# A change to a kernel

A Trainium2 kernel in raw Bass. Each change is traced through the code before it is run; then its result is given, and at the end why.

## The inputs

From the reference program:

~~~python
D_MODEL = 1024
BATCH = 1
SEQ = 512
DEPTH = 2
N_BRANCHES = 4
BRANCH_WIDTH = D_MODEL // 4
HEAD_DIM = 64
N_HEADS = BRANCH_WIDTH // HEAD_DIM
HGRN_CHUNK = 64
IDX_HEADS = 8
IDX_DIM = 32
TOPK_MAX = 256
Q_BLOCK = 128
ROPE_THETA = 10000.0
RWKV_W_LORA = 32
RWKV_A_LORA = 32
RWKV_V_LORA = 32
RWKV_G_LORA = 64
RWKV_COLS = 3 * BRANCH_WIDTH + RWKV_W_LORA + RWKV_A_LORA + RWKV_G_LORA
D_FF = 4 * D_MODEL
NORM_EPS = 1e-6
RWKV_GN_EPS = 64e-5
MASK_VALUE = -1e30
COL_SIZES = (
    BRANCH_WIDTH, BRANCH_WIDTH, BRANCH_WIDTH, BRANCH_WIDTH,
    BRANCH_WIDTH, BRANCH_WIDTH, BRANCH_WIDTH,
    IDX_HEADS * IDX_DIM, IDX_DIM, IDX_HEADS,
    RWKV_COLS,
    BRANCH_WIDTH, BRANCH_WIDTH, BRANCH_WIDTH, N_HEADS,
    N_BRANCHES * D_MODEL,
)
IN_COLS = sum(COL_SIZES)
kernel_name = 'hybrid_gated_hgrn2_dsa_rwkv7_fox'
F32 = jnp.float32
_drawn_inputs = setup_inputs
def setup_inputs(seed: int = 0) -> dict:
    key = jax.random.key(seed)
    ks = jax.random.split(key, 32)
    W = BRANCH_WIDTH
    def nrm(k, shape, scale):
        return scale * jax.random.normal(k, shape, F32)
    def gain(k, n):
        return 1.0 + nrm(k, (DEPTH, n), 0.02)
    return {
        'x': nrm(ks[0], (BATCH, SEQ, D_MODEL), 1.0),
        'norm_mix_pre': gain(ks[1], D_MODEL),
        'norm_mix_post': gain(ks[2], D_MODEL),
        'norm_mlp_pre': gain(ks[3], D_MODEL),
        'norm_mlp_post': gain(ks[4], D_MODEL),
        'w_in': nrm(ks[5], (DEPTH, D_MODEL, IN_COLS), D_MODEL ** -0.5),
        'w_branch': nrm(ks[6], (DEPTH, N_BRANCHES, W, D_MODEL), W ** -0.5),
        'w_out': nrm(ks[7], (DEPTH, D_MODEL, D_MODEL), D_MODEL ** -0.5),
        'hgrn_lb_logits': nrm(ks[8], (DEPTH, W), 1.0),
        'hgrn_norm_w': gain(ks[9], HEAD_DIM),
        'fox_f_bias': 2.0 + nrm(ks[10], (DEPTH, N_HEADS), 0.5),
        'rwkv_mu': jax.random.uniform(ks[11], (DEPTH, RWKV_COLS), F32),
        'rwkv_w0': -3.0 + nrm(ks[12], (DEPTH, W), 1.0),
        'rwkv_w2': nrm(ks[13], (DEPTH, RWKV_W_LORA, W), 0.5 * RWKV_W_LORA ** -0.5),
        'rwkv_a0': nrm(ks[14], (DEPTH, W), 0.5),
        'rwkv_a2': nrm(ks[15], (DEPTH, RWKV_A_LORA, W), RWKV_A_LORA ** -0.5),
        'rwkv_g2': nrm(ks[16], (DEPTH, RWKV_G_LORA, W), RWKV_G_LORA ** -0.5),
        'rwkv_k_k': 0.85 + nrm(ks[17], (DEPTH, W), 0.05),
        'rwkv_k_a': 1.0 + nrm(ks[18], (DEPTH, W), 0.05),
        'rwkv_r_k': nrm(ks[19], (DEPTH, N_HEADS, HEAD_DIM), 0.1),
        'rwkv_ln_w': gain(ks[20], W),
        'rwkv_ln_b': nrm(ks[21], (DEPTH, W), 0.02),
        'rwkv_v0': nrm(ks[22], (DEPTH - 1, W), 0.5),
        'rwkv_v1': nrm(ks[23], (DEPTH - 1, W, RWKV_V_LORA), W ** -0.5),
        'rwkv_v2': nrm(ks[24], (DEPTH - 1, RWKV_V_LORA, W), RWKV_V_LORA ** -0.5),
        'w_up': nrm(ks[25], (DEPTH, D_MODEL, D_FF), D_MODEL ** -0.5),
        'w_down': nrm(ks[26], (DEPTH, D_FF, D_MODEL), D_FF ** -0.5),
    }
def setup_inputs(seed=0):
    import zlib
    import numpy as np
    out = dict(_drawn_inputs(seed))
    spreads = {}
    factors = {'norm_mlp_pre': 2.72,
     'norm_mlp_post': 2.907,
     'hgrn_norm_w': 13.517,
     'rwkv_ln_w': 19.107,
     'rwkv_ln_b': 18.539,
     'norm_mix_post': 2.749,
     'fox_f_bias': 5.521,
     'rwkv_r_k': 4.058}
    for name, (base, spread) in spreads.items():
        noise = np.random.default_rng([zlib.crc32(name.encode()), seed]).standard_normal(out[name].shape)
        drawn = base * np.exp(spread * noise) if base else spread * noise
        out[name] = jnp.asarray(drawn.astype(out[name].dtype))
    for name, factor in factors.items():
        out[name] = (out[name] * factor).astype(out[name].dtype)
    return out
~~~

## The kernel

This version passes the check below. Parts that the changes do not touch are left out, as marked.

~~~python
import numpy as np
import concourse.bass as bass
from concourse import mybir
from contextlib import ExitStack
LAYERS, T, D = 2, 512, 1024
P = 128
KT = D // P
W = D // 4
HD = 64
H = W // HD
NT = T // P
FT = W // P
IH, IDIM, TOPK = 8, 32, min(256, T // 4)
# ... lines 14 to 19 left out
HT = T // 2
HALF = [slice(n * HT, (n + 1) * HT) for n in range(2)]
# ... lines 22 to 26 left out
SM_IK, SM_F, SM_IW = 0, 32, 64
# ... lines 28 to 78 left out
    at = 0
    def place(key, steps, limit):
        nonlocal at
        at = max(at, min(at + steps, END[INDEX[limit]]))
# ... lines 83 to 86 left out
        at = max(at, end)
# ... lines 88 to 150 left out
CC, _n = {}, 0
for name, n in (("ones", P), ("eps", 1), ("ident", P), ("blk", P), ("roth", P), ("roti", P), ("rep", P), ("reprot", P),
                ("cneg", P), ("slt", P), ("sle", P), ("sgt", P), ("sel", H), ("seg", T)):
    CC[name] = _n
# ... lines 155 to 158 left out
def constants():
# ... lines 160 to 176 left out
    sel = np.zeros((P, H))
# ... lines 178 to 194 left out
class Signal:
    def __init__(self, handle, name, per_layer):
        self.handle, self.name, self.per_layer, self.count = handle, name, per_layer, 0
    def at(self, layer, k):
        return self.handle, layer * self.per_layer + k
    def up(self, times=1):
        self.count += times
        return self.handle, 1
def trunk_kernel(nc, x_in, wproj, wmerge, wrest, par_in, con_in, mask_in, rope_in, out):
# ... lines 204 to 206 left out
    MUL, ADD, SUB = ALU.mult, ALU.add, ALU.subtract
    ctx = ExitStack()
    with ctx:
        def sb(name, shape, dt=f32):
            return ctx.enter_context(nc.sbuf_tensor(name, shape, dt))
        signals = []
        def signal(name, per_layer):
            signals.append(Signal(ctx.enter_context(nc.semaphore(name)), name, per_layer))
            return signals[-1]
        x = sb("x", [P, KT, T])
        hn = [sb(f"hn_{n}", [P, KT, T], f32r) for n in ("hi", "lo")]
        y = [sb(f"y_{n}", [P, 2, FT, T], f32r) for n in ("hi", "lo")]
        whi = sb("w_hi", [P, SLOTS, CH], f32r)
        wlo0 = nc.sbuf_base
        wraw = sb("w_raw", [P, SLOTS, CH])
        assert nc.sbuf_base == wlo0 + SLOTS * CH * 4
        wlo = nc.alloc_sbuf_tensor_at("w_lo", [P, SLOTS, CH], f32r, offset=wlo0)
# ... lines 224 to 228 left out
        slab0 = nc.sbuf_base
        slab = sb("slab", [P, 20, FT * T])
        assert nc.sbuf_base == slab0 + 20 * FT * T * 4
        wx = [nc.alloc_sbuf_tensor_at(f"wx_{n}", [P, 2, CH], dt, offset=slab0 + i * FT * T * 4)
# ... lines 233 to 242 stand in the diff
        rstd = sb("rstd", [P, T])
        small = sb("small", [P, T])
        iw = sb("iw", [P, NT, IH])
        st = sb("st", [P, FT, HD])
        lb = sb("lb", [P, 2, FT])
        col = sb("col", [P, 8, 8])
        rstd_t = sb("rstd_t", [P, NT])
        npre = sb("next_pre", [P, KT])
        v1st = sb("v1st", [P, FT, T])
        ps = [ctx.enter_context(nc.psum_tensor(f"bank{i}", [P, 512], f32)) for i in range(8)]
        def S(i, half=None):
            v = slab[:, i, :].rearrange("p (t n) -> p t n", t=FT)
            return v if half is None else v[:, half, :]
        def C(name, lo=0, hi=P, n=P):
            return con[lo:hi, CC[name]:CC[name] + n]
        def pcol(name, i=0, lo=0, hi=P):
            return par[lo:hi, PC[name] + i:PC[name] + i + 1]
        def gain_col(name, m):
            return npre[:, m:m + 1] if name == "npre" else pcol(name, m)
        def heads(ap):
            return ap.rearrange("p (h t) -> p h t", h=H)
        def over_heads(ap):
            return ap[:, None, :].to_broadcast([P, H, P])
# ... lines 266 to 269 left out
        def level_half(side, k, n, half):
            m = (side * len(LEVELS) + k) * P
            v = halves(msk[:, m:m + P], n, half)
            return v[:, None, :, :].to_broadcast([P, H, P // (2 * n), n])
        def level(side, k):
            m = (side * len(LEVELS) + k) * P
# ... lines 276 to 282 left out
        v2w = par[0:32, NPAR + 320:NPAR + 576]
        once = ctx.enter_context(nc.semaphore("tables_loaded"))
        ones_loaded = ctx.enter_context(nc.semaphore("ones_loaded"))
        par_first = ctx.enter_context(nc.semaphore("params_first_loaded"))
# ... lines 287 to 292 stand in the diff
        rope_in_ = signal("rope_loaded", 16)
        w_arrived = [ctx.enter_context(nc.semaphore(f"weights_arrived_{s}")) for s in range(SLOTS + 2)]
        par_loaded = signal("params_loaded", 32)
        x_tiles = signal("x_updated", 4 * KT)
        dense_done = signal("dense_done", UNITS)
        w_hi_done = signal("weights_hi_ready", CHUNKS)
        w_split = signal("weights_split", CHUNKS)
        act_took = signal("act_took_dense", ACT0)
# ... lines 301 to 307 stand in the diff
        o_sq = signal("out_squared", KT + 4)
        d_sq = signal("down_squared", KT + 4)
        out_half = signal("out_first_half_done", 4)
        down_half = signal("down_first_half_done", 4)
        down_half_took = signal("down_first_half_added", 4)
        sumsq = signal("sum_of_squares", 6)
# ... lines 314 to 319 stand in the diff
        h_hi = signal("h_hi_ready", 4 * KT)
        h_ready = signal("h_ready", 4 * KT)
        h_raw = signal("h_normalized_raw", KT)
        h_norm_hi = signal("h_normalized_hi", KT)
# ... lines 324 to 356 left out
        at_lg = signal("logits_ready", 32)
# ... lines 358 to 366 left out
        d_c = signal("d_cumulated", 1)
        d_bc = signal("d_cumulated_broadcast", H)
# ... lines 369 to 420 left out
        def _(sp):
# ... lines 422 to 427 left out
            def load_x(i):
                n, k0, k1 = X_PARTS[i]
                sp.dma_start(x[:, k0:k1, HALF[n]], x_rows[:, k0:k1, HALF[n]]).then_inc(x_loaded[i], 16)
# ... lines 431 to 441 left out
            sp.dma_start(con[:, NHEAD:NCON], con_in[:, NHEAD:NCON]).then_inc(once, 16)
# ... lines 443 to 473 left out
            for i in range(4):
                n, k0, k1 = i // 2, i % 2 * 4, i % 2 * 4 + 4
                sp.wait_ge(x_tiles.handle, LAYERS * 4 * KT + n * KT + k1)
                sp.dma_start(out_rows[:, k0:k1, HALF[n]], x[:, k0:k1, HALF[n]]).then_inc(stored, 16)
            sp.wait_ge(stored, 64)
        @block.tensor
        def _(pe):
            pe.wait_ge(ones_loaded, 16)
            pe.wait_ge(cleared, 1)
            mm = pe.matmul
            with pe.Fori(0, LAYERS) as L:
# ... lines 485 to 534 left out
                def enter():
                    for n in range(2):
                        for pair in range(2):
                            if n == 0:
                                pe.wait_ge(*w_split.at(L, 2 * pair + 2))
                            for k in range(KT):
                                if pair == 0:
                                    pe.wait_ge(*h_ready.at(L, n * KT + k + 1))
                                for d in (2 * pair, 2 * pair + 1):
                                    ins = product3(bank(d)[:, HALF[n]], weights(d, k), [v[:, k, HALF[n]] for v in u], k == 0, k == KT - 1)
                                    if n == 1 and k == KT - 1:
                                        ins.then_inc(*dense_done.up())
                                if (n, pair, k) == (1, 1, 3):
                                    pe.wait_ge(*entry_added.at(L, 1))
                                    mm(ps[5][:, :], C("ones"), xsq[:, 0, :]).then_inc(*sumsq.up())
                    step[0] = END[3]
                def half_sum(b, n, first, last, *terms):
                    for k, term in enumerate(terms):
                        ins = mm(ps[b][:, HALF[n]], C("ones"), term[:, HALF[n]], start=first and k == 0, stop=last and k == len(terms) - 1)
                    if last:
                        ins.then_inc(*sumsq.up())
                def attention(which, q, k, v, pt):
                    base = 16 * which
                    def logits(p):
# ... lines 559 to 563 left out
                        for side in range(2):
                            lo = side * HD
                            ins = mm(ps[4 + side][:, 0:n], q[lo:lo + HD, t, b * P:(b + 1) * P], k[lo:lo + HD, t, 0:n],
                                     start=True, stop=last)
                            if last:
# ... lines 569 to 575 stand in the diff
                            pe.wait_ge(*at_pt.at(L, base + i))
                        for j in range(i // H + 1):
                            ins = pe.transpose(ps[6][:, j * P:(j + 1) * P], S(6 + i % 4 // 2, i % 2)[:, j * P:(j + 1) * P],
                                               C("ident"))
                        ins.then_inc(*at_tr.up())
                    def outputs(p):
# ... lines 582 to 586 left out
                        for j in range(b + 1):
                            for side in range(2):
                                i, h = 2 * p + side, 2 * t + side
                                ins = mm(ps[7][side * HD:(side + 1) * HD, o0:o0 + P], v[:, j, h * HD:(h + 1) * HD],
# ... lines 591 to 612 left out
                def lora_out(i_, b):
                    lo = i_ // FT * 32
# ... lines 615 to 627 left out
                for lv in range(8):
                    dense(("a_level", lv))
                    pe.wait_ge(*a_ops.at(L, lv + 1))
                    for pair in (0, 2):
                        if lv:
                            pe.wait_ge(*a_sc_used.at(L, (lv - 1) * NT + pair + 2))
                        for i in range(4):
                            c, t = pair + i // 2, i % 2
                            cs = slice(c * P, (c + 1) * P)
                            for b in (pair, pair + 1):
                                lo = (b % 2) * HD
# ... lines 639 to 659 left out
                v_ = slab[:, 4, :].rearrange("p (c n) -> p c n", c=NT)
                kh_ = slab[:, 7, :].rearrange("p (c n) -> p c n", c=NT)
                pe.wait_ge(*act_took.at(L, TAKEN_BY["act"][INDEX[("ai", 1)]]))
                for c in range(NT):
# ... lines 664 to 667 left out
                    for t in range(FT):
                        for h in (2 * t, 2 * t + 1):
                            lo = (h % 2) * HD
# ... lines 671 to 676 left out
                    for h in range(H):
                        lo, t = (h % 2) * HD, h // 2
# ... lines 679 to 684 left out
                for t in range(FT):
                    mm(ps[4 + t][:, :], C("blk"), S(19, t), start=True, stop=True).then_inc(*a_ss.up())
# ... lines 687 to 693 left out
                for r, (src, t, con_name) in enumerate(((8, 0, "roth"), (8, 1, "roth"), (9, 0, "roth"), (9, 1, "roth"),
# ... lines 695 to 697 left out
                    mm(ps[4 + r % 2][:, :], C(con_name), S(src, t), start=True, stop=True).then_inc(*b_rot.up())
                    dense(("b_rope", r))
                mm(ps[6][:, :], C("rep", 0, IDIM), small[0:IDIM, :], start=True, stop=True).then_inc(*b_rep.up())
                pe.wait_ge(*b_rope.at(L, 5))
                mm(ps[4][:, :], C("reprot", 0, IDIM), small[0:IDIM, :], start=True, stop=True).then_inc(*b_rot.up())
# ... lines 703 to 706 left out
                for b in range(1, NT):
                    for t in range(2):
                        if n_ix:
                            pe.wait_ge(*b_relu.at(L, n_ix))
                        for j in range(4):
                            lo = j * IDIM
                            mm(ps[4 + j][:, 0:(b + 1) * P], S(11)[lo:lo + IDIM, t, b * P:(b + 1) * P],
                               S(0, 1)[lo:lo + IDIM, 0:(b + 1) * P], start=True, stop=True).then_inc(*b_ix.up())
# ... lines 715 to 737 left out
                for t in range(FT):
                    pe.wait_ge(*c_sq.at(L, t + 1))
                    mm(ps[4 + t][:, :], C("blk"), S(5, t), start=True, stop=True).then_inc(*c_ss.up())
                dense(("c_prep", 0))
                for t in range(FT):
                    pe.wait_ge(*c_vgs.at(L, 2))
                    pe.wait_ge(*c_bsq.at(L, 1 + t))
                    mm(ps[6 + t][:, :], C("blk"), S(0, t), start=True, stop=True).then_inc(*c_ss.up())
# ... lines 746 to 762 left out
                for c in range(NT):
                    cs = slice(c * P, (c + 1) * P)
                    for i, ops in ((0, ((BB, AA), (KK, AA))), (2, ((BB, RT), (KK, RT))), (4, ((AA, BB),))):
# ... lines 766 to 771 left out
                        for m, (a_, b_) in enumerate(ops):
                            for t in range(FT):
                                for side in range(2):
                                    lo = side * HD
# ... lines 776 to 809 left out
                    for t in range(FT):
                        for side in range(2):
                            lo = side * HD
# ... lines 813 to 830 left out
                    def pair(t):
                        for side in range(2):
                            h = 2 * t + side
                            yield slice(side * HD, side * HD + HD), slice(h * HD, (h + 1) * HD), slice(h * P, (h + 1) * P)
                    for t in range(FT):
                        ts_ = slice(t * P, (t + 1) * P)
                        for ls, hs, hp in pair(t):
                            mm(ps[6][ls, ts_], st[ls, t, :], RT[ls, t, cs], start=True, stop=False)
                        for ls, hs, hp in pair(t):
                            mm(ps[6][ls, ts_], U_[:, hs], RBm[:, hp], start=False, stop=False)
                        for ls, hs, hp in pair(t):
                            ins = mm(ps[6][ls, ts_], tm[2][:, c, hs], RKm[:, hp], start=False, stop=True)
                    ins.then_inc(*c_y.up())
                    for t in range(FT):
                        ts_ = slice(t * HD, (t + 1) * HD)
                        for ls, hs, hp in pair(t):
                            mm(ps[7][ls, ts_], tm[1][:, c, hs], U_[:, hs], start=True, stop=False)
                        for ls, hs, hp in pair(t):
                            ins = mm(ps[7][ls, ts_], tm[0][:, c, hs], tm[2][:, c, hs], start=False, stop=True)
# ... lines 850 to 853 left out
                for t in range(FT):
                    mm(ps[4 + t][:, :], C("blk"), S(3, t), start=True, stop=True).then_inc(*c_mean.up())
                dense(("c_norm", 0))
                for t in range(FT):
# ... lines 858 to 860 left out
                    mm(ps[6 + t][:, :], C("blk"), S(5, t), start=True, stop=True).then_inc(*c_var.up())
                dense(("c_norm", 1))
                for t in range(FT):
                    pe.wait_ge(*c_cen.at(L, 1))
                    mm(ps[4 + t][:, :], lora[64:128, t * P:(t + 1) * P], S(15, 0)[64:128, :], start=True, stop=True)\
                        .then_inc(*c_g.up())
# ... lines 867 to 876 stand in the diff
                attention(1, S(10), S(11), slab[:, 12, :].rearrange("p (c n) -> p c n", c=NT), 8)
                dense("branches")
                outs = INDEX[("out", 0)]
                o0 = CHUNK_OF[outs]
# ... lines 881 to 896 left out
                        ins = out_rows_of(m, k)
                    ins.then_inc(*dense_done.up())
                for n in range(2):
                    for m in range(4, KT):
                        if n == 0:
                            pe.wait_ge(*w_split.at(L, o0 + m + 1))
# ... lines 903 to 923 stand in the diff
                def ready(q, b, j):
                    pe.wait_ge(*w_split.at(L, q * 16 + (MLP_CHUNK0 + 16 * b + j + 1)))
                    pe.wait_ge(*dve_took.at(L, q * 16 + (DVE0 + 16 * b + j - 3)))
                def units(q, b, times, j0, j1):
                    for j in range(j0, j1):
                        ready(q, b, j)
                        for k in range(KT):
                            if j == 8:
                                pe.wait_ge(*u_ready.at(L, q * 8 + (8 * b + k + 1)))
                            ins = unit(q, b, j, k, hn if j < 8 else u)
                        ins.then_inc(*dense_done.up(times))
                for n in range(2):
                    for pair in range(2):
                        if n == 0:
                            pe.wait_ge(*w_split.at(L, MLP_CHUNK0 + 2 * pair + 2))
                        for k in range(KT):
                            if pair == 0:
                                pe.wait_ge(*h_ready.at(L, (2 + n) * KT + k + 1))
                            for j in (2 * pair, 2 * pair + 1):
                                ins = unit(0, 0, j, k, hn, HALF[n])
                                if n == 1 and k == KT - 1:
                                    ins.then_inc(*dense_done.up())
                            if (n, pair, k) == (0, 0, 2):
                                pe.wait_ge(*o_sq.at(L, 12))
                                half_sum(0, 1, False, True, tmp[:, 2, :], tmp[:, 3, :])
# ... lines 949 to 954 left out
                mm(ps[1][:, :], C("ones"), xsq[:, 0, :]).then_inc(*sumsq.up())
                units(0, last, 1, 11, 12)
                for n in range(2):
                    for j in range(12, 16):
                        if n == 0:
                            ready(0, last, j)
# ... lines 961 to 980 stand in the diff
        def _(act):
            fn = act.activation
            def link(ins, sig=act_step):
                ins.then_inc(*sig.up())
                act.wait_ge(*sig.at(L, sig.count))
            act.dma_start(par[:, 0:NPAR], par_in[0:1, :, 0:NPAR].rearrange("a p n -> (a p) n")).then_inc(par_first, 16)
            act.dma_start(con[:, 0:NHEAD], con_in[:, 0:NHEAD]).then_inc(ones_loaded, 16)
            act.preload_act_table(ACT.Ln)
            act.wait_ge(par_first, 16)
            def split_x(m, n, hi, gain):
                fn(hi[:, m, HALF[n]], x[:, m, HALF[n]], ACT.Copy, scale=gain_col(gain, m)).then_inc(*h_hi.up())
                return fn(xsq[:, m, HALF[n]], x[:, m, HALF[n]], ACT.Square)
            for n in range(2):
                for m in range(KT):
                    act.wait_ge(x_tiles.handle, n * KT + m + 1)
                    fn(u[0][:, m, HALF[n]], x[:, m, HALF[n]], ACT.Copy, scale=pcol("pre", m)).then_inc(h_hi.handle, 1)
# ... lines 997 to 999 left out
                    fn(xsq[:, m, HALF[n]], x[:, m, HALF[n]], ACT.Square).then_inc(in_sq.handle, 1)
            with act.Fori(0, LAYERS) as L:
# ... lines 1002 to 1068 left out
                def norm_hi(m):
                    act.wait_ge(*h_raw.at(L, m + 1))
                    fn(hn[0][:, m, :], tmp[:, m % 4, :], ACT.Copy).then_inc(*h_norm_hi.up())
                def norm_rstd(total, done, b, cols=slice(0, T), **bias):
                    act.wait_ge(*sumsq.at(L, total))
                    link(fn(rstd[:, cols], ps[b][:, cols], ACT.Ln, scale=1.0 / D, **bias))
                    fn(rstd[:, cols], rstd[:, cols], ACT.Exp, scale=-0.5).then_inc(*rstd_done.up())
# ... lines 1076 to 1238 left out
                X_, XT_, R_ = c_halves[4:7]
                for c in range(NT):
                    take(("c_mask", c, 1))
                    for k_ in range(11):
                        act.wait_ge(*c_xx.at(L, 11 * c + k_ + 1))
                        n = LEVELS[k_ // 2 + 1]
                        tgt, bk, side = (X_, 5, 0) if k_ % 2 == 0 and k_ < 10 else (XT_, 6, 1)
# ... lines 1246 to 1282 left out
                fn(s5, s5, ACT.Ln, bias=C("ones", SM_F, SM_F + H, 1)).then_inc(*d_ln.up())
                take(("d_prep", 0))
                for h in range(H):
                    act.wait_ge(*d_bc.at(L, h + 1))
# ... lines 1287 to 1292 left out
                def out_taken(m, n=None):
                    cols = slice(0, T) if n is None else HALF[n]
                    act.wait_ge(*(out_half.at(L, m - 3) if n == 0 else dense_done.at(L, outs + m + 1)))
                    if n == 0 and m > 4:
                        act.wait_ge(*added.at(L, m - 4))
# ... lines 1298 to 1300 left out
                    fn(tmp[:, m % 4, cols] if m else rstd[:, :], b_, ACT.Square).then_inc(*o_sq.up())
                    if n != 0:
                        fn(mix[:, m, cols], b_, ACT.Copy).then_inc(*act_took.up())
# ... lines 1304 to 1333 left out
                def square(m, n=None):
                    cols = slice(0, T) if n is None else HALF[n]
                    act.wait_ge(*(down_half_took.at(L, m - 3) if n == 0 else dve_took.at(L, DVE0 + 16 * (QUARTERS - 1) + 8 + m + 1)))
                    if n == 0 and m > 4:
                        act.wait_ge(*added.at(L, 3 + m - 4))
                    fn(tmp[:, m % 4, cols] if m else rstd[:, :], acc[:, m, cols], ACT.Square).then_inc(*d_sq.up())
# ... lines 1340 to 1344 left out
                def relu(q, b, j, times):
# ... lines 1346 to 1348 left out
                    fn(tmp[:, j % 4, :], ps[4 + j % 4][:, :], ACT.Relu).then_inc(*relu_done.up(times))
# ... lines 1350 to 1394 left out
        def _(pool):
# ... lines 1396 to 1403 left out
            with pool.Fori(0, LAYERS) as L:
# ... lines 1405 to 1412 left out
                def add_square(squares, j, m):
                    pool.wait_ge(*squares.at(L, m + 1))
                    if m > 1:
                        pool.wait_ge(*added.at(L, 3 * j + m - 1))
                    pool.tensor_tensor(rstd[:, :], rstd[:, :], tmp[:, m % 4, :], ADD).then_inc(*added.up())
                first_out = CHUNK_OF[INDEX[("out", 0)]]
                for c in range(AHEAD + 1, MLP_CHUNK0 + AHEAD + 1):
# ... lines 1420 to 1422 left out
                    for d in range(MLP0):
                        name, m, kind, _ = DENSE[d]
                        if kind == "br" and name != "branch0" and CHUNK_OF[d] == c - AHEAD - ((name, m // 4) == ("branch1", 0)):
                            pool.wait_ge(*product.at(L, TAKEN_BY["dve"][d]))
                            pool.tensor_tensor(acc[:, m, :], acc[:, m, :], tmp[:, m % 4, :], ADD).then_inc(*merged.up())
# ... lines 1428 to 1438 left out
                for j in range(16):
                    if 10 <= j < 13:
                        add_square(d_sq, 1, j - 9)
                    lo_ahead(0, QUARTERS - 1, j, 1)
                    if j < KT - 1:
                        if j:
                            pool.wait_ge(*xsummed.at(L, j))
                        pool.tensor_tensor(xsq[:, 0, :], xsq[:, 0, :], xsq[:, j + 1, :], ADD).then_inc(*xsummed.up())
        @block.vector
        def _(dve):
            tt, ts, stt = dve.tensor_tensor, dve.tensor_scalar, dve.scalar_tensor_tensor
            def link(ins, sig=dve_step):
                ins.then_inc(*sig.up())
                dve.wait_ge(*sig.at(L, sig.count))
            dve.wait_ge(cleared, 1)
            dve.wait_ge(par_first, 16)
            for i, (n, k0, k1) in enumerate(X_PARTS):
                dve.wait_ge(x_loaded[i], 16)
                dve.sem_inc(x_tiles.handle, k1 - k0)
                for m in range(k0, k1):
                    dve.wait_ge(h_hi.handle, n * KT + m + 1)
                    stt(u[1][:, m, HALF[n]], x[:, m, HALF[n]], pcol("pre", m), u[0][:, m, HALF[n]].bitcast(f32), MUL, SUB)\
                        .then_inc(h_ready.handle, 1)
                    for c in {(0, 0): (0,), (0, 7): (2,)}.get((n, m), ()):
                        dve.wait_ge(w_hi_done.handle, c + 1)
                        if c:
# ... lines 1465 to 1470 stand in the diff
            dve.wait_ge(masks_ready, 1)
            with dve.Fori(0, LAYERS) as L:
                def carry_wait():
                    dve.sem_inc(carrier, 1)
                def norm_raw(m):
                    if m >= 4:
                        dve.wait_ge(*h_norm.at(L, m - 3))
                    stt(tmp[:, m % 4, :], x[:, m, :], pcol("pre", m), rstd[:, :], MUL, MUL).then_inc(*h_raw.up())
                def norm_lo(m):
                    dve.wait_ge(*h_norm_hi.at(L, m + 1))
                    tt(hn[1][:, m, :], tmp[:, m % 4, :], hn[0][:, m, :].bitcast(f32), SUB).then_inc(*h_norm.up())
                def residual_enter(done, src, gain, part, split_gain, first, n, between={}):
                    cols = HALF[n]
                    dve.wait_ge(*rstd_done.at(L, done))
                    base = [0] * KT
                    def scale(m):
                        stt(src[:, m, cols], src[:, m, cols], pcol(gain, m), rstd[:, cols], MUL, MUL).then_inc(*dve_step.up())
                        base[m] = dve_step.count
                    def add(m):
                        dve.wait_ge(*dve_step.at(L, base[m]))
                        tt(x[:, m, cols], x[:, m, cols], src[:, m, cols], ADD).then_inc(*x_tiles.up())
                    def lo(m):
                        dve.wait_ge(*h_hi.at(L, first + m + 1))
                        stt(part[1][:, m, cols], x[:, m, cols], gain_col(split_gain, m), part[0][:, m, cols].bitcast(f32), MUL, SUB)\
                            .then_inc(*h_ready.up())
                    for m in range(KT + 2):
                        if m in between:
                            between[m]()
                        if m < KT:
                            scale(m)
                        if 0 < m <= KT:
                            add(m - 1)
                        if m > 1:
                            lo(m - 2)
                def split(src, hi, lo, sig):
                    link(dve.tensor_copy(hi, src))
                    tt(lo, src, hi.bitcast(f32), SUB).then_inc(*sig.up())
# ... lines 1508 to 1598 left out
                for lv in range(8):
                    for c in range(NT):
                        dve.wait_ge(*a_sc.at(L, lv * NT + c + 1))
                        if lv == 0:
                            tt(heads(AT[c]), heads(ps[4 + c][:, :]), over_heads(C("ident")), MUL).then_inc(*a_sc_used.up())
                        else:
                            carry_wait()
                            n_ = LEVELS[lv - 1]
                            dve.copy_predicated(halves(AT[c], n_, 1).rearrange("p (h b) n -> p h b n", h=H),
                                                level_half(0, lv - 1, n_, 1), packed(ps[4 + c][:, 0:256], n_)
                                                .rearrange("p (h b) n -> p h b n", h=H)).then_inc(*a_sc_used.up())
# ... lines 1610 to 1697 left out
                def softmax(which, bias, between=()):
# ... lines 1699 to 1710 left out
                    def masked(i):
# ... lines 1712 to 1714 left out
                        dve.wait_ge(*at_lg.at(L, base + i + 1))
# ... lines 1716 to 1782 left out
                dve.tensor_copy(heads(X_), over_heads(C("ident")))
                dve.tensor_copy(heads(XT_), over_heads(C("ident")))
                link(dve.tensor_copy(heads(PPs[1]), over_heads(C("ident"))))
                for c in range(NT):
# ... lines 1787 to 1806 left out
                    for lv in range(1, 7):
# ... lines 1808 to 1810 left out
                        dve.copy_predicated(halves(PPs[lv % 2], n, 0).rearrange("p (h b) n -> p h b n", h=H),
                                            level_half(1, lv, n, 0), packed(ps[4][:, 0:256], n)
                                            .rearrange("p (h b) n -> p h b n", h=H)).then_inc(*c_ppu.up())
                        link(dve.tensor_copy(heads(PPs[(lv + 1) % 2]), over_heads(C("ident"))))
                        gated(("c_level", c, lv, 1))
                    gated(("c_out", c, 1))
                    if c + 1 < NT:
                        dve.tensor_copy(heads(X_), over_heads(C("ident")))
                        dve.wait_ge(*c_u.at(L, c + 1))
                        dve.tensor_copy(heads(XT_), over_heads(C("ident")))
                    dve.wait_ge(*c_s.at(L, c + 1))
                    for t in range(FT):
                        ins = tt(st[:, t, :], st[:, t, :], ps[7][:, t * HD:(t + 1) * HD], ADD)
# ... lines 1824 to 1829 left out
                for t in range(FT):
                    ins = stt(S(3, t), ps[4 + t][:, :], -1.0 / HD, S(3, t), MUL, ADD)
                link(ins, c_cen)
                dve.wait_ge(*c_var.at(L, 2))
                for t in range(FT):
                    ins = ts(S(5, t), ps[6 + t][:, :], 1.0 / HD, GN_EPS, MUL, ADD)
# ... lines 1836 to 1838 left out
                for t in range(FT):
                    ins = ts(S(3, t), S(3, t), pcol("lnw", t), pcol("lnb", t), MUL, ADD)
                link(ins)
                link(tt(slab[:, 3, :], slab[:, 3, :], slab[:, 0, :], ADD))
# ... lines 1843 to 1848 left out
                split(S(3), y[0][:, 0, :, :], y[1][:, 0, :, :], y_ready)
                f_, t5, c5 = small[SM_F:SM_F + H, :], S(13, 0)[SM_F:SM_F + H, :], S(13, 1)[SM_F:SM_F + H, :]
                link(ts(f_, f_, pcol("foxb", 0, SM_F, SM_F + H), None, ADD))
                stt(t5, f_, -1.0, f_, MUL, ALU.max).then_inc(*d_abs.up())
                link(ts(f_, f_, 0.0, None, ALU.min))
                gated_to(END[INDEX[("branch2", 1)]])
# ... lines 1855 to 1862 stand in the diff
                softmax(1, lambda b, h, n: S(14 + h // 2, h % 2)[:, 0:n])
# ... lines 1864 to 1871 stand in the diff
                    r_ = tmp[:, m % 4, :]
                    dve.wait_ge(*relu_done.at(L, q * KT + (8 * b + m + 1)))
                    tt(r_, ps[4 + m % 4][:, :], r_, MUL).then_inc(*dve_took.up(times))
                    dve.wait_ge(*dve_took.at(L, q * 16 + (DVE0 + 16 * b + m + 1)))
# ... lines 1876 to 1878 left out
                def added_down(q, b, m, times):
                    dve.wait_ge(*dense_done.at(L, q * 16 + (MLP0 + 16 * b + 8 + m + 1)))
                    tt(acc[:, m, :], acc[:, m, :], ps[4 + m % 4][:, :], ADD).then_inc(*dve_took.up(times))
                def added_half(m, n):
                    cols = HALF[n]
                    dve.wait_ge(*(down_half.at(L, m - 3) if n == 0 else dense_done.at(L, MLP0 + 16 * (QUARTERS - 1) + 8 + m + 1)))
                    tt(acc[:, m, cols], acc[:, m, cols], ps[4 + m % 4][:, cols], ADD)\
                        .then_inc(*(down_half_took if n == 0 else dve_took).up())
# ... lines 1887 to 1895 left out
                dve.wait_ge(*sumsq.at(L, 4))
                v_ = xsq[:, 1, :]
                dve.wait_ge(*xsummed.at(L, KT - 1))
# ... lines 1899 to 1908 stand in the diff
def pack_weights(inputs):
    w_in, w_branch = np.asarray(inputs["w_in"]), np.asarray(inputs["w_branch"])
    w_out, w_up, w_down = (np.asarray(inputs[n]) for n in ("w_out", "w_up", "w_down"))
# ... lines 1912 to 1914 left out
    for l in range(LAYERS):
# ... lines 1916 to 1918 left out
        small[:, SM_F:SM_F + H] = wl[:, D_F:D_F + H]
# ... lines 1920 to 1933 left out
def pack_params(inputs):
    par = np.zeros((LAYERS, P, PAR), np.float32)
    a = {k: np.asarray(v) for k, v in inputs.items()}
    for l in range(LAYERS):
# ... lines 1938 to 1941 left out
        for name, key in (("pre", "norm_mix_pre"), ("post", "norm_mix_post"), ("mpre", "norm_mlp_pre"),
# ... lines 1943 to 1958 left out
def kernel(**inputs):
# ... lines 1960 to 1963 left out
    con, msk, rope = constants()
# ... lines 1965 to 1974 left out
~~~

## The check

Each version is built for the chip and then run in the instruction-level simulator with its race detector on. The run must end, and the outputs must be finite and agree with the reference within bounds. A version can fail by a data race, a semaphore race, a deadlock, NaN or inf, wrong values, a read of memory that it has not written, or a refusal by the build. The simulator fills memory that was never written with NaN and refuses most reads of bytes that still belong to an earlier tile.

## Change 1, to the kernel above

~~~diff
--- before.py
+++ after.py
@@ -233,10 +233,13 @@
               for n, dt, i in (("hi", f32r, 4), ("lo", f32r, 6), ("raw", f32, 6))]
         acc = slab[:, 16:20, :].rearrange("p a (t n) -> p (a t) n", n=T)
         mix = slab[:, 0:4, :].rearrange("p a (t n) -> p (a t) n", n=T)
+        cum = [nc.alloc_sbuf_tensor_at(f"cum_{n}", [P, T], f32r, offset=slab0 + (4 * FT + i) * T * 4) for i, n in enumerate(("hi", "lo"))]
         xsq = mix
         u = [nc.alloc_sbuf_tensor_at(f"u_{n}", [P, KT, T], f32r, offset=slab0 + (8 + 4 * i) * FT * T * 4)
              for i, n in enumerate(("hi", "lo"))]
         con = sb("con", [P, NCON])
+        tab_r = sb("tables_r", [P, 2 * P + H], f32r)
+        ident_r, cneg_r, sel_r = tab_r[:, 0:P], tab_r[:, P:2 * P], tab_r[:, 2 * P:2 * P + H]
         msk = sb("msk", [P, 2 * len(LEVELS) * P], u8)
         par = sb("par", [P, PAR])
         tmp = sb("tmp", [P, 4, T])
@@ -287,6 +290,7 @@
         masks_loaded = ctx.enter_context(nc.semaphore("masks_loaded"))
         x_loaded = [ctx.enter_context(nc.semaphore(f"x_loaded_{i}")) for i in range(4)]
         masks_ready = ctx.enter_context(nc.semaphore("masks_ready"))
+        tables_rounded = ctx.enter_context(nc.semaphore("tables_rounded"))
         cleared = ctx.enter_context(nc.semaphore("buffers_cleared"))
         carrier = ctx.enter_context(nc.semaphore("wait_carrier"))
         stored = ctx.enter_context(nc.semaphore("out_stored"))
@@ -301,7 +305,7 @@
         dve_took = signal("dve_took_dense", DVE0 + 16 * QUARTERS)
         relu_done = signal("relu_ready", 8 * QUARTERS)
         hid_hi = signal("hidden_hi_ready", 8 * QUARTERS)
-        dve_step = signal("dve_step", 193)
+        dve_step = signal("dve_step", 201)
         act_step = signal("act_step", 9)
         in_sq = signal("entry_squared", 2 * KT)
         entry_added = signal("entry_squares_added", 1)
@@ -314,6 +318,8 @@
         added = signal("squares_added", 6)
         xsummed = signal("x_squares_added", KT - 1)
         v_ready = signal("eps_term_ready", 1)
+        o_total = signal("out_squares_added", 3)
+        d_total = signal("down_squares_added", 2)
         rstd_done = signal("rstd_by_exp", 5)
         rstd_tr = signal("rstd_transposed", 1)
         rstd_col = signal("rstd_column_ready", 1)
@@ -569,7 +575,7 @@
                                 ins.then_inc(*at_lg.up())
                         if not last:
                             for side in range(2):
-                                mm(ps[4 + side][:, b * P:n], C("ident"), C("cneg"), start=False, stop=True).then_inc(*at_lg.up())
+                                mm(ps[4 + side][:, b * P:n], ident_r, cneg_r, start=False, stop=True).then_inc(*at_lg.up())
                     def transposed(i):
                         pe.wait_ge(*at_p.at(L, base + i + 1))
                         if i:
@@ -867,10 +873,12 @@
                 dense("D")
                 pe.wait_ge(*y_ready.at(L, 2))
                 dense(("d_prep", 0))
+                pe.wait_ge(tables_rounded, 1)
                 pe.wait_ge(*d_c.at(L, 1))
                 for h in range(H):
-                    mm(ps[4 + h][:, :], con[SM_F:SM_F + H, CC["sel"] + h:CC["sel"] + h + 1].to_broadcast([H, P]),
-                       S(13, 1)[SM_F:SM_F + H, :], start=True, stop=True).then_inc(*d_bc.up())
+                    one = sel_r[SM_F:SM_F + H, h:h + 1].to_broadcast([H, P])
+                    mm(ps[4 + h][:, :], one, cum[1][SM_F:SM_F + H, :], start=True, stop=False)
+                    mm(ps[4 + h][:, :], one, cum[0][SM_F:SM_F + H, :], start=False, stop=True).then_inc(*d_bc.up())
                 dense(("d_prep", 1))
                 pe.wait_ge(*d_bcu.at(L, H))
                 pe.wait_ge(*act_took.at(L, TAKEN_BY["act"][INDEX[("dv", 1)]]))
@@ -903,21 +911,14 @@
                         for k in range(KT):
                             ins = out_rows_of(m, k, HALF[n])
                         ins.then_inc(*(out_half if n == 0 else dense_done).up())
-                        if (n, m) == (0, 6):
+                        if (n, m) == (1, 4):
                             pe.wait_ge(*act_took.at(L, TAKEN_BY["act"][outs]))
-                            pe.wait_ge(*added.at(L, 3))
-                            pe.wait_ge(*o_sq.at(L, 5))
-                            half_sum(4, 0, True, False, rstd[:, :], tmp[:, 0, :])
-                        elif (n, m) == (0, 7):
-                            pe.wait_ge(*o_sq.at(L, 6))
-                            half_sum(4, 0, False, False, tmp[:, 1, :])
-                        elif (n, m) == (1, 4):
-                            pe.wait_ge(*o_sq.at(L, 8))
-                            half_sum(4, 0, False, True, tmp[:, 2, :], tmp[:, 3, :])
+                            pe.wait_ge(*o_total.at(L, 1))
+                            half_sum(4, 0, True, True, tmp[:, 0, :])
                         elif (n, m) == (1, 7):
                             pe.wait_ge(*act_took.at(L, TAKEN_BY["act"][outs + 4]))
-                            pe.wait_ge(*o_sq.at(L, 10))
-                            half_sum(0, 1, True, False, rstd[:, :], tmp[:, 0, :], tmp[:, 1, :])
+                            pe.wait_ge(*o_total.at(L, 3))
+                            half_sum(0, 1, True, False, tmp[:, 0, :])
                 def unit(q, b, j, k, src, cols=slice(0, T)):
                     return product3(ps[4 + j % 4][:, cols], weights(MLP_CHUNK0 + 16 * b + j, k), [v[:, k, cols] for v in src],
                                     k == 0, k == KT - 1)
@@ -961,20 +962,13 @@
                         for k in range(KT):
                             ins = unit(0, last, j, k, u, HALF[n])
                         ins.then_inc(*(down_half if n == 0 else dense_done).up())
-                        if (n, j) == (0, 14):
-                            pe.wait_ge(*v_ready.at(L, 1))
-                            pe.wait_ge(*added.at(L, 6))
-                            pe.wait_ge(*d_sq.at(L, 5))
-                            half_sum(0, 0, True, False, xsq[:, 1, :], rstd[:, :], tmp[:, 0, :])
-                        elif (n, j) == (0, 15):
-                            pe.wait_ge(*d_sq.at(L, 6))
-                            half_sum(0, 0, False, False, tmp[:, 1, :])
-                        elif (n, j) == (1, 12):
-                            pe.wait_ge(*d_sq.at(L, 8))
-                            half_sum(0, 0, False, True, tmp[:, 2, :], tmp[:, 3, :])
+                        if (n, j) == (1, 12):
+                            pe.wait_ge(*d_total.at(L, 1))
+                            half_sum(0, 0, True, True, xsq[:, 1, :])
                         elif (n, j) == (1, 15):
+                            pe.wait_ge(*d_total.at(L, 2))
                             pe.wait_ge(*d_sq.at(L, 11))
-                            half_sum(4, 1, True, False, xsq[:, 1, :], rstd[:, :], tmp[:, 0, :], tmp[:, 1, :], tmp[:, 2, :])
+                            half_sum(4, 1, True, False, xsq[:, 1, :], tmp[:, 1, :], tmp[:, 2, :])
                             pe.wait_ge(*d_sq.at(L, 12))
                             half_sum(4, 1, False, True, tmp[:, 3, :])
         @block.scalar
@@ -1465,6 +1459,9 @@
                             dve.wait_ge(w_split.handle, c)
                         tt(wchunk(1, SLOT[c]), wload(SLOT[c]), wchunk(0, SLOT[c]).bitcast(f32), SUB).then_inc(w_split.handle, 1)
             dve.wait_ge(once, ONCE)
+            dve.tensor_copy(ident_r, C("ident"))
+            dve.tensor_copy(cneg_r, C("cneg"))
+            dve.tensor_copy(sel_r, C("sel", n=H)).then_inc(tables_rounded, 1)
             dve.wait_ge(masks_loaded, 16)
             NM = 2 * len(LEVELS) * P
             dve.tensor_copy(msk[:, :], slab[:, 16:18, :].rearrange("p a n -> p (a n)")[:, 0:NM]).then_inc(masks_ready, 1)
@@ -1855,8 +1852,8 @@
                 dve.wait_ge(*d_ln.at(L, 1))
                 link(tt(t5, t5, f_, SUB))
                 carry_wait()
-                dve.tensor_tensor_scan(c5, C("ones", SM_F, SM_F + H, P)[:, 0:1].to_broadcast([H, T]), t5, 0.0, MUL, ADD)\
-                    .then_inc(*d_c.up())
+                link(dve.tensor_tensor_scan(c5, C("ones", SM_F, SM_F + H, P)[:, 0:1].to_broadcast([H, T]), t5, 0.0, MUL, ADD))
+                split(c5, *(v[SM_F:SM_F + H, :] for v in cum), d_c)
                 gated(("d_prep", 0))
                 gated(("d_prep", 1))
                 dve.wait_ge(*d_bcu.at(L, H))
@@ -1864,8 +1861,24 @@
                 gated("branches")
                 split_merged(KT - 2)
                 split_merged(KT - 1)
-                for n in range(2):
-                    residual_enter(2 + n, mix, "post", hn, "mpre", (2 + n) * KT, n)
+                def gather(total, n, k, sig):
+                    return tt(total[:, HALF[n]], total[:, HALF[n]], tmp[:, k, HALF[n]], ADD).then_inc(*sig.up())
+                t0 = tmp[:, 0, :]
+                dve.wait_ge(*added.at(L, 3))
+                dve.wait_ge(*o_sq.at(L, 5))
+                link(tt(t0[:, HALF[0]], t0[:, HALF[0]], rstd[:, HALF[0]], ADD))
+                for k in range(1, 4):
+                    dve.wait_ge(*o_sq.at(L, 5 + k))
+                    gather(t0, 0, k, o_total if k == 3 else dve_step)
+                    dve.wait_ge(*(o_total.at(L, 1) if k == 3 else dve_step.at(L, dve_step.count)))
+                dve.wait_ge(*o_sq.at(L, 9))
+                tt(t0[:, HALF[1]], t0[:, HALF[1]], rstd[:, HALF[1]], ADD).then_inc(*o_total.up())
+                def second_half():
+                    dve.wait_ge(*o_sq.at(L, 10))
+                    dve.wait_ge(*o_total.at(L, 2))
+                    gather(t0, 1, 1, o_total)
+                residual_enter(2, mix, "post", hn, "mpre", 2 * KT, 0, {5: second_half})
+                residual_enter(3, mix, "post", hn, "mpre", 3 * KT, 1)
                 dve.wait_ge(*acc0.at(L, 1))
                 carry_wait()
                 def hidden(q, b, m, times):
@@ -1899,10 +1912,20 @@
                 link(ts(v_, ps[1][:, :], 1.0 / D, EPS, MUL, ADD))
                 stt(v_, v_, EPS * D / P, v_, MUL, MUL).then_inc(*v_ready.up())
                 added_down(0, QUARTERS - 1, 3, 1)
-                for m in range(4, KT):
-                    added_half(m, 0)
+                dve.wait_ge(*added.at(L, 6))
+                dve.wait_ge(*v_ready.at(L, 1))
+                link(tt(v_, v_, rstd[:, :], ADD))
+                added_half(4, 0)
+                for k in range(4):
+                    if k < 3:
+                        added_half(5 + k, 0)
+                    dve.wait_ge(*d_sq.at(L, 5 + k))
+                    gather(v_, 0, k, d_total if k == 3 else dve_step)
+                    dve.wait_ge(*(d_total.at(L, 1) if k == 3 else dve_step.at(L, dve_step.count)))
                 added_half(4, 1)
                 added_half(5, 1)
+                dve.wait_ge(*d_sq.at(L, 9))
+                gather(v_, 1, 0, d_total)
                 residual_enter(4, acc, "mpost", u, "npre", 4 * KT, 0, {4: lambda: added_half(6, 1), 6: lambda: added_half(7, 1)})
                 residual_enter(5, acc, "mpost", u, "npre", 5 * KT, 1)
     return signals
~~~

### Trace

1. Hunks in order.
- `cum` hi/lo: two f32r [P, T] views over the slab. `tab_r`: a new [P, 2*P + H] f32r buffer.
- New semaphore `tables_rounded`. `dve_step` goes from 193 to 201 per layer. `o_total` (3) and `d_total` (2) are new.
- PE: the causal mask uses `ident_r, cneg_r`. The broadcast of the cumulated forget gate becomes two f32r matmuls per head.
- PE: sums over `out` and `down` squares drop to fewer terms, in banks 4, 0 and again 0, 4.
- DVE: three table copies before the loop. The scan is linked and then split into `cum`.
- DVE: adds squares into `tmp[:, 0, :]` and `xsq[:, 1, :]`.

2. Space and place of `cum`. T = 512 and FT = 2, so a slab row is 4096 bytes. The offset `(4 * FT + i) * T * 4` is 16384 and 18432, which are the halves of slab row 4. In branch D the printed rows include 6 and 7 (probabilities), 10 to 12, 13 (`c5`), and 14 to 15 (bias), and row 4 is not among them. `wx` hi also starts at row 4, but the lines that load it are left out. `tab_r` adds 260 * 4 = 1040 bytes; SLOTS, CH and PAR are not printed, so the total cannot be formed.

3. Operands. Are the f32r inputs written under their own names? `dve.tensor_copy(ident_r, C("ident"))` and its two neighbours write `tab_r`; `split(c5, ..., d_c)` writes both `cum` parts on partitions 32 to 35. Stationary and moving parts both start at partition 32, a legal row tile. Each bank gets start on the `cum[1]` product and stop on the `cum[0]` product, so the sum is hi + lo. This closes.

4. Order of the tables. Only the third copy increments `tables_rounded`. The Trainium skill's ScalarE/VectorE queue statement says strict FIFO, and the PE wait follows the last copy. An earlier `attention` for branch B, if it uses `cneg_r`, has no `tables_rounded` wait in the printed lines, but the `b_rope` waits before it depend on increments that, by name, are DVE's and come later in its queue. The definition of `last` is left out.

5. `o_total`. Increments: the k = 3 gather gives 1, the half-1 addition gives 2, `second_half` gives 3. That equals the declared 3. PE waits for 1 after (1, 4) and for 3 after (1, 7). Half 0 holds rstd + tmp 0..3. Half 1 holds rstd + tmp 0 + tmp 1, and the later `half_sum(0, 1, False, True, tmp[:, 2, :], tmp[:, 3, :])` supplies the rest. The terms are complete.

6. Can DVE stall at `o_sq` 9? PE issues `dense_done` for (1, 4) before it waits for `o_total` 1, and DVE has given that already. `second_half` waits for `o_sq` 10 after `add(3)`. ACT's order between `split_x` and `out_taken(5, 1)` is left out, so that point stays open.

7. `d_total`. The k = 3 gather gives 1 and `gather(v_, 1, 0, d_total)` gives 2, equal to the declared 2. Half 0 holds v_ + rstd + tmp 0..3. Half 1 holds v_ + rstd + tmp 0, and PE adds tmp 1, 2 and 3. `added_half(5 + k, 0)` is issued before the wait for the next square, so ACT's `down_half_took` needs are met. No cycle.

8. `dve_step`: does 193 + new increments equal 201? Each `link` with no `sig` adds one, and each `gather` given `dve_step` adds one.
- `link(dve.tensor_tensor_scan(...))`: 1.
- inside `split(c5, ...)`, `link(dve.tensor_copy(hi, src))`: 1, total 2.
- `link(tt(t0[:, HALF[0]], ...))`: 1, total 3.
- first gather loop, k = 1 and 2: 2, total 5.
- `link(tt(v_, v_, rstd[:, :], ADD))`: 1, total 6.
- second gather loop, k = 0, 1 and 2: 3, total 9.

9. Is one `dve_step` increment removed somewhere? The old scan incremented `d_c`. The two `residual_enter` calls still do eight `scale` each. The removed `added_half` loop used `down_half_took`. The old `link(ts(v_, ps[1]...))` stays. Nothing is removed, so the layer has nine more.

10. Was 193 exact? `at` gives `layer * self.per_layer + k`. Had the old code incremented fewer times, the first link of layer 1 would wait for a value one too high and stop for ever; had it incremented more, the layer-1 links would pass early. The passing version therefore needs 193 exactly, and the new count is 202 against a declared 201.

11. What follows in layer 1? After layer 0 the semaphore stands at 202. The first link of layer 1 increments to 203 but waits for 201 + 1 = 202, already met. Every later `link` on `dve_step` is one short in the same way, so the consumer of each such result is held only by the result before it. The Trainium skill's VectorE page warns that the DRAIN does not make a same-engine read after write safe, so these are unordered accesses.

12. Does anything meet this earlier? `Signal` stores `name`, which no printed line uses, and `trunk_kernel` ends with `return signals`, which hands `name`, `count` and `per_layer` to the caller. Most of the body of `kernel` is left out. Those three fields serve a comparison of `count` with `per_layer` while the kernel is built; that comparison would see 202 against 201 and stop there. If it is absent, step 11 is met in the run.

13. Weighing. The tables, sums, `o_total` and `d_total` hold up as printed. The `dve_step` constant is wrong by one on every schedule. A refusal by the count check at build comes first if that check exists, as the returned list suggests; otherwise a data race in the second layer. The forecast is failure, most likely at build, with the race as the alternative.

Verdict before the run: the build refuses it (chance of passing: 4 in 100).

### Result

The version failed with a data race.

~~~text
PsumBankConflict: PSUM bank conflict (core 0): DVE READ(bank4) and the earlier PE WRITE(bank4) both use PSUM bank 4, partitions 0-31, and nothing orders them: the earlier instruction is PE instruction #5061 and engine DVE is only synchronized with PE instructions through #4978.
Prior Instruction I-9662 :  PE Matmult out=[dt.float32@bank4_set+256:[[512, 128], [1, 256]]] in=[dt.float32r@u_lo_56_set+1792:[[4096, 128], [1, 256]], dt.float32r@w_hi_set+384:[[4096, 128], [1, 128]]] start_tensor_calc=False stop_tensor_calc=False tile_size=(128, 128) tile_position=(0, 0) 
Current Instruction I-19437 : DVE TensorTensor wait:S[down_first_half_done]>=R[DVE_tmp_19434] out=[dt.float32@slab_set+18432:[[20480, 128], [1, 256]]] in=[dt.float32@slab_set+18432:[[20480, 128], [1, 256]], dt.float32@bank4_set:[[512, 128], [1, 256]]] op=AluOpType.add  update:S[down_first_half_added]++1
~~~

## Trying a fix

The current instruction is `added_half(4, 0)` on DVE: it waits for `down_first_half_done` and reads bank 4, columns 0 to 255. The earlier PE instruction #5061 writes columns 256 to 511: unit (1, 12). DVE's wait covers PE only through #4978. Before the change PE waited for `d_sq` 5 after (0, 14); ACT's square behind it waits for `down_half_took` 1, hence for this read. The change removed that wait, and `d_total` 1 comes only after unit (1, 12). PE must wait for `down_half_took` 1 before that unit; `d_total` 1 protects the later banks. Dropping `o_sq` 5 removes the like wait for `out` m = 4, whose bank is likely 0. Step 8's count also holds: nine new `dve_step` increments need 202, or layer 1's links pass early.

~~~diff
--- before.py
+++ after.py
@@ -306,5 +306,5 @@
         relu_done = signal("relu_ready", 8 * QUARTERS)
         hid_hi = signal("hidden_hi_ready", 8 * QUARTERS)
-        dve_step = signal("dve_step", 201)
+        dve_step = signal("dve_step", 202)
         act_step = signal("act_step", 9)
         in_sq = signal("entry_squared", 2 * KT)
@@ -907,4 +907,6 @@
                 for n in range(2):
                     for m in range(4, KT):
+                        if (n, m) == (1, 4):
+                            pe.wait_ge(*o_sq.at(L, 5))
                         if n == 0:
                             pe.wait_ge(*w_split.at(L, o0 + m + 1))
@@ -958,4 +960,6 @@
                 for n in range(2):
                     for j in range(12, 16):
+                        if (n, j) == (1, 12):
+                            pe.wait_ge(*down_half_took.at(L, 1))
                         if n == 0:
                             ready(0, last, j)
~~~

PE now enters (1, 12) only after DVE has read bank 4, and enters `out` (1, 4) only after ACT's first-half square. Neither wait closes a cycle: `down_half` 1 and `out_half` 1 are given long before, and `v_ready` and `added` 6 need nothing from unit (1, 12). The count 202 follows from 193 plus nine. The remaining risk is layer 1, which the first fault hid, and left-out lines that leaned on removed waits; a pass is more likely than not. Chance of passing: 77 in 100.

The patched version passed the check.

The pass confirms the patch: PE's first product of (1, 12) now waits for DVE's read of bank 4, so the patch cures the fault. It gives up only that overlap and, with the `o_sq` wait, any between ACT's first-half square of `out` m = 4 and PE's products of `out` (1, 4); the additions that the change moved to DVE stay there. The `o_sq` hunk and the count 202 were not tested alone, so neither is proven by this run. That `out` m = 4 uses bank 0 was a guess at left-out lines. The patched version was not run on a chip.

## Why change 1 failed

The deciding rule is the message's bank conflict, which the Trainium skill's PSUM page backs: disjoint columns of one bank and quadrant still collide, with error 1004 and wrong reads. A chip is harmed when the two overlap.

Before the change, the wait for `d_sq` 5 protected DVE's read.

The count has its own rule: `at` multiplies the declared number by the layer, so it must equal a layer's increments.

The trace in hindsight. Step 7 went wrong. It took "`added_half(5 + k, 0)` is issued before the wait for the next square" as enough and tested only for a cycle. It never asked what the deleted `pe.wait_ge(*d_sq.at(L, 5))` had protected. `ps[4 + j % 4]` puts j = 12 in bank 4 for both halves, and `added_half` reads `ps[4 + m % 4]`; with no wait in front of n = 1, the overlap was visible. Step 5 likewise checked the terms for `out` but not the removed `o_sq` waits.

Steps 8 to 10 counted rightly: 202 increments against 201. The patched version sets 202. The count was not what the message reports; its effect in layer 1 was not run in isolation. Step 12 supposed a count check from `return signals`; the version reached the simulator with 201, so no such refusal happened, and step 13 ranked on it. Step 13 also says that the sums, `o_total` and `d_total` "hold up as printed"; for `d_total` that is false, because its first wait comes only after the products of (1, 12). For `o_total` the printed lines do not settle it, because the bank of `out` m = 4 is left out.

To carry over. When a block removed from PE carries waits as well as matmuls, find for each wait which PSUM bank's reader it protected, and check that a remaining wait, direct or through another engine, still orders that reader before the next write to the same bank and quadrant, even in other columns.
